# A change to a kernel

A Trainium2 kernel in raw Bass. Each change is traced through the code before it is run; then its result is given, and at the end why.

## The inputs

From the reference program:

~~~python
D_MODEL = 1024
BATCH = 1
SEQ = 2048
DEPTH = 1
DEC_BATCH = 8
DEC_SEQ = 8
PAST_LEN = 4096
PAGE_SIZE = 128
SSM_WIDTH = D_MODEL // 2
SSM_GROUP = 16
N_SSM_GROUPS = SSM_WIDTH // SSM_GROUP
SSM_STATE = 64
ATTN_WIDTH = D_MODEL - SSM_WIDTH
HEAD_DIM = 64
N_HEADS = ATTN_WIDTH // HEAD_DIM
N_KV_HEADS = 2
GQA = N_HEADS // N_KV_HEADS
KV_WIDTH = N_KV_HEADS * HEAD_DIM
IN_WIDTH = SSM_WIDTH + ATTN_WIDTH + 2 * KV_WIDTH
WINDOW = 128
BLOCK = 128
NUM_BUCKETS = 32
MAX_DISTANCE = 128
N_EXPERT_GROUPS = 4
EXPERTS_PER_GROUP = 4
N_EXPERTS = N_EXPERT_GROUPS * EXPERTS_PER_GROUP
TOP_K = 2
D_EXPERT = 256
N_MOD = 6
EPS = 1e-6
NEG_INF = -1e30
kernel_name = "hymba_s5_swa_sink_hmoe_decode_step"
~~~

The reference program's inputs, by name, type and shape:

~~~text
x_prompt: float32 [1, 2048, 1024]
x_sample: float32 [8, 8, 1024]
cache_k: float32 [1, 8, 128, 2, 64]
cache_v: float32 [1, 8, 128, 2, 64]
state_ssm_re: float32 [1, 8, 32, 64]
state_ssm_im: float32 [1, 8, 32, 64]
c_prompt: float32 [1, 1024]
c_sample: float32 [8, 1024]
rel_bias_table: float32 [32, 8]
w_ada: float32 [1, 1024, 6144]
b_ada: float32 [1, 6144]
g_pre_mix: float32 [1, 1024]
g_post_mix: float32 [1, 1024]
g_pre_ffn: float32 [1, 1024]
g_post_ffn: float32 [1, 1024]
w_in: float32 [1, 1024, 1280]
ssm_lam_re: float32 [1, 32, 64]
ssm_lam_im: float32 [1, 32, 64]
ssm_log_dt: float32 [1, 32]
ssm_b_re: float32 [1, 32, 64, 16]
ssm_b_im: float32 [1, 32, 64, 16]
ssm_c_re: float32 [1, 32, 16, 64]
ssm_c_im: float32 [1, 32, 16, 64]
ssm_d: float32 [1, 512]
w_glu: float32 [1, 512, 512]
b_glu: float32 [1, 512]
attn_sinks: float32 [1, 8]
g_ssm_out: float32 [1, 512]
g_attn_out: float32 [1, 512]
w_out: float32 [1, 1024, 1024]
w_group_router: float32 [1, 1024, 4]
b_group_router: float32 [1, 4]
w_expert_router: float32 [1, 1024, 4, 4]
b_expert_router: float32 [1, 4, 4]
w_exp_gate: float32 [1, 16, 1024, 256]
w_exp_up: float32 [1, 16, 1024, 256]
w_exp_down: float32 [1, 16, 256, 1024]
~~~

## The kernel

This version passes the check below. Parts that the changes do not touch are left out, as marked.

~~~python
import math
from contextlib import ExitStack
import numpy as np
import concourse.bass as bass
from concourse import mybir
F32 = mybir.dt.float32
F32R = mybir.dt.float32r
BF16 = mybir.dt.bfloat16
I32 = mybir.dt.int32
U32 = mybir.dt.uint32
ALU = mybir.AluOpType
ACT = mybir.ActivationFunctionType
AX = mybir.AxisListType
P = 128
D = 1024
# ... lines 16 to 20 left out
NT = NPT + 1
# ... lines 22 to 27 left out
NG, GC, NST = 32, 16, 64
L = 8
NCH = SEQ // L
WIN = 128
NBUCKET = 32
NH, NKV, GQ = 8, 2, 4
NE, EPG, NEG_ = 16, 4, 4
DE = 256
EPS = 1e-6
MASKED = -1e30
class Semaphores:
# ... lines 39 to 42 left out
    def get(self, name):
        self.held.append(self.nc.alloc_semaphore(name=name))
# ... lines 45 to 62 left out
    def sem(self, name):
        return self.top.get(f"{self.tag}_{name}")
# ... lines 65 to 68 left out
        self.area, self.at = area, at
        own = lambda name, a, shape: nc.alloc_sbuf_tensor_at(f"route_{name}", shape, F32, offset=at + a * D * 4)
        self.wgu, self.wd, self.o = own("wgu", 0, [P, 12 * D]), own("wd", 12, [P, 6 * D]), own("o", 18, [P, 2, D])
# ... lines 72 to 78 left out
        self.rc, self.before = (s.stack.enter_context(s.nc.sbuf_tensor(f"route_{n}", [P, w], F32, side="right")) for n, w in (("rc", RCW), ("before", P)))
# ... lines 80 to 87 left out
        self.eng, self.sem, self.base, self.n = eng, sem, 0, 0
# ... lines 89 to 95 left out
def three_products(nc, out, hi, lo, w_hi, w_lo, first, final):
    nc.tensor.matmul(out, hi, w_hi, start=first, stop=False)
    nc.tensor.matmul(out, hi, w_lo, start=False, stop=False)
    return nc.tensor.matmul(out, lo, w_hi, start=False, stop=final)
# ... lines 100 to 124 left out
def front(nc, T, top, cT):
    with Stage(nc, top, "fr") as s:
# ... lines 127 to 131 left out
        hi, lo = (hl[:, :, n, :].rearrange("p b (k n) -> p b k n", k=KD) for n in range(2))
# ... lines 133 to 150 left out
        st = s.sb("st", [P, 4, 4])
# ... lines 152 to 175 left out
        stored = [s.sem("st_even"), s.sem("st_odd")]
# ... lines 177 to 276 left out
        def _(pool):
# ... lines 278 to 284 left out
            for h in range(2):
                at = 64 + 32 * h
# ... lines 287 to 324 left out
        def _(act):
# ... lines 326 to 356 left out
            def out(t):
                act.wait_ge(rstd_ready, t + 2 if t else 1)
                if t:
                    act.wait_ge(stored[(t + 1) % 2], (t + 1) // 2 * 16)
                for c, (c0, n) in enumerate(cols):
                    act.wait_ge(mm_done, t * 3 + c + 1)
                    A(proj[:, (t + 1) % 2, c0:c0 + n], ps_m[:, c, 0:n], ACT.Copy, scale=st[:, (t + 1 if t else 0) % 4, 3:4]).then_inc(out_a, 1)
# ... lines 364 to 383 left out
            def split(k):
                act.wait_ge(w_in[k], 16)
                A(whi[:, k, :], raw[k], ACT.Copy, scale=gcol[:, k:k + 1]).then_inc(rounded, 1)
# ... lines 387 to 537 left out
        def _(dve):
# ... lines 539 to 666 left out
            def power_tables():
                up, down = slice(0, NST), slice(NST, P)
# ... lines 669 to 825 left out
        self.loaded, self.masked, self.widened, self.done, self.moved = (s.sem(n) for n in ("tab_loaded", "masked", "widened", "bias_done", "bias_moved"))
# ... lines 827 to 902 left out
def s5(nc, T, top, cT, first, proj_stored):
    with Stage(nc, top, "s5") as s:
# ... lines 905 to 911 left out
        A, B = s.sb("A", [P, 2, NCH + DB]), s.sb("B", [P, 2, NCH])
# ... lines 913 to 923 left out
        turned, added, g_ready, a_ready, b_ready, h_ready = (s.sem(n) for n in ("turned", "added", "g_ready", "a_ready", "b_ready", "h_ready"))
# ... lines 925 to 1012 left out
            def out(g):
                act.wait_ge(y_done, g + 1)
                if g >= 2:
                    act.wait_ge(y_flipped, g - 1)
                C(yT[:, g % 2, :], ps_v[:, 0:NCH + DB], ACT.Copy).then_inc(yT_ready, 1)
# ... lines 1018 to 1126 left out
        def _(dve):
# ... lines 1128 to 1139 left out
            def scan(g):
# ... lines 1141 to 1150 left out
                vec.tensor_copy(ss[:, :, g:g + 1], ps_s[:, par, NCH:NCH + DB].unsqueeze(2)).then_inc(turned, 1)
                dve.wait_ge(turned, g * 3 + 3)
# ... lines 1153 to 1159 left out
                vec.tensor_tensor(A[:, par, 1:NCH], G[:, par, 0:NCH - 1], cos[:, 0:NCH - 1], ALU.mult).then_inc(a_ready, 1)
# ... lines 1161 to 1176 left out
            dve.wait_ge(turned, 3 * NG)
# ... lines 1178 to 1185 left out
RG = 32
PIECES = 4
class MixingWeights:
    def __init__(self, held, plan):
# ... lines 1190 to 1193 left out
        at = -(-held.nc.sbuf_base // 32) * 32
        area = sb("area", [P, 2 * (2 + KD), D], F32R)
        plan.place(held.nc, area, at)
        self.hi, self.lo = area[:, 0:2 + KD, :], area[:, 2 + KD:, :]
# ... lines 1198 to 1204 left out
        self.y, self.at, self.z2 = sb("y", [P, 2, SW]), sb("at", [P, 2, AW]), sb("z2", [P, 2, SW])
# ... lines 1206 to 1221 left out
    def split(self, nc, pool, T, first, early):
        first.results.all_stored(pool)
        nc.gpsimd.memset(self.w_rt[:, :, NR:], 0.0).then_inc(self.padded, 1)
        for r in range(3):
            load_sample_mod(pool, T, self.mod[:, 1, r, :], 2 + r, self.smods)
        self.load_raw(pool, T, 0)
        self.load_raw(pool, T, 1)
        early.clear()
        for k in range(2 + KD):
            pool.wait_ge(self.odd if k % 2 else self.even, (k // 2 + 1) * 16)
            nc.gpsimd.tensor_copy(self.hi[:, k, :], self.raw[:, k % 2, :]).then_inc(self.rounded, 1)
            pool.wait_ge(self.rounded, k + 1)
            for n in range(PIECES):
                c = slice(n * D // PIECES, (n + 1) * D // PIECES)
                last = nc.gpsimd.tensor_tensor(self.lo[:, k, c], self.raw[:, k % 2, c], self.hi[:, k, c].bitcast(F32), ALU.subtract)
            last.then_inc(self.rest, 1)
            pool.wait_ge(self.rest, k + 1)
            if k < KD:
                self.load_raw(pool, T, k + 2)
        self.load(pool, T)
        pool.wait_ge(self.smods, 3 * 2 * DB * 16)
        pool.wait_ge(self.rows_in, 10 * 16)
        pool.wait_ge(self.padded, 1)
# ... lines 1245 to 1257 left out
def attention(nc, T, top, mw, first, early, staging):
# ... lines 1259 to 1261 left out
    with Stage(nc, top, "at") as s:
# ... lines 1263 to 1268 left out
        nm, ds = s.sb("nm", [P, 2, NH]), s.sb("ds", [P, 2, NH])
# ... lines 1270 to 1277 left out
        ps_s, ps_q, ps_t, ps_o = s.ps("ps_s", [P, 4, 512]), s.ps("ps_q", [P, 512]), s.ps("ps_t", [P, 2, 512]), s.ps("ps_o", [P, 512])
        (in_even, in_odd, sunk, q_flipped, k_flipped, q_moved, k_moved, summed, o_moved, scored, biased, shifted, exped, es_ready, turned, pt_a, pt_v,
         attended, den, rden, o_out, st_even, st_odd) = (s.sem(n) for n in (
# ... lines 1281 to 1294 left out
        def _(sp):
# ... lines 1296 to 1325 left out
            for p in range(LASTP + 1):
# ... lines 1327 to 1329 left out
                if p == PRE_LOAD:
# ... lines 1331 to 1335 left out
                    for t in range(2):
                        sp.dma_start(mw.y[:, t, :], T["y"][t * P:(t + 1) * P, :]).then_inc(pre_in, 16)
                        sp.dma_start(mw.at[:, t, :], T["attn"][t * P:(t + 1) * P, :]).then_inc(pre_in, 16)
# ... lines 1339 to 1345 left out
        def _(act):
            A = nc.scalar.activation
            def queries(p):
# ... lines 1349 to 1355 left out
                else:
                    A(qT[:, ORDER[p] % 2, :, :].rearrange("p g n -> p (g n)"), ps_q[:, :], ACT.Copy, scale=-HD ** -0.5).then_inc(q_moved, 1)
            def sums(p):
                if ORDER[p] != "S":
                    act.wait_ge(summed, DONE[p])
                    A(oT[:, :], ps_o[:, :], ACT.Copy).then_inc(o_moved, 1)
            def exps(p, half, kv):
# ... lines 1363 to 1372 left out
                if half and kv:
                    act.wait_ge(shifted, p + 1)
                    A(es[:, p % 2, :], ds[:, p % 2, :], ACT.Exp).then_inc(es_ready, 1)
            def probs(p, half):
                act.wait_ge(turned, 2 * p + half + 1)
                if ORDER[p] == "S":
                    n = 2 * half
                    A(s_pn[:, n, :], ps_t[0:DT, 0, P:2 * P], ACT.Copy)
                    A(s_pc[:, n, :], ps_t[:, 0, 0:P], ACT.Copy).then_inc(pt_a, 1)
                else:
                    b0, h = blocks_of(ORDER[p])[0], HEADS[half][0]
                    A(pT[:, b0:, h:h + 2, :], ps_t[:, 0, :].rearrange("p (h k n) -> p k h n", h=2, k=2)[:, b0:, :, :], ACT.Copy).then_inc(pt_a, 1)
# ... lines 1385 to 1416 left out
        def _(dve):
# ... lines 1418 to 1425 left out
            def minima(p, half):
# ... lines 1427 to 1437 left out
                else:
                    k0 = WIN * blocks_of(ORDER[p])[0]
                    dve.wait_ge(sunk, 1)
                    for h in HEADS[half]:
                        at = h % 2 * 2 * WIN
# ... lines 1443 to 1445 left out
                if half:
                    n, from_ = (NB, s_sink) if ORDER[p] == "S" else (NH, sink)
                    dve.wait_ge(biased, 2 * p + 2)
                    vec.tensor_tensor(ds[:, p % 2, 0:n], from_[:, :], nm[:, p % 2, 0:n], ALU.add).then_inc(shifted, 1)
            def probs(p, half):
                dve.wait_ge(turned, 2 * p + half + 1)
# ... lines 1452 to 1464 left out
            def out(p):
                dve.wait_ge(rden, p + 1)
                dve.wait_ge(attended, p + 1)
                if ORDER[p] == "S":
                    for half, bank in enumerate((ps_o, ps_q)):
                        c = slice(half * NKV, (half + 1) * NKV)
                        last = vec.tensor_tensor(s_o[:, c, :, :].rearrange("p k b d -> p k (b d)"), bank[:, :].rearrange("p (k m) -> p k m", k=NKV),
                                                 rd[:, p % 2, c].unsqueeze(2).broadcast_to([P, NKV, 4 * HD]), ALU.mult)
                    last.then_inc(o_out, 1)
                else:
                    t = ORDER[p]
                    if t >= 2:
                        dve.wait_ge(tile_out[t % 2], t // 2 * 16)
                    vec.tensor_tensor(o[:, t % 2, :].rearrange("p (k g d) -> p k g d", k=NKV, g=GQ), ps_o[:, :].rearrange("p (g k d) -> p k g d", g=GQ, k=NKV),
                                      rd[:, p % 2, :].rearrange("p (k g) -> p k g", k=NKV).unsqueeze(3).broadcast_to([P, NKV, GQ, HD]), ALU.mult).then_inc(o_out, 1)
# ... lines 1480 to 1512 left out
        def _(pe):
# ... lines 1514 to 1544 left out
            def scores(p, half):
# ... lines 1546 to 1556 left out
                else:
                    t = ORDER[p]
                    k0 = WIN * blocks_of(t)[0]
                    for g in range(2):
                        for kv in range(NKV):
                            rows, h = slice(kv * HD, (kv + 1) * HD), kv * GQ + 2 * half + g
                            at = g * 2 * WIN
# ... lines 1564 to 1566 left out
            def turn(p, half):
# ... lines 1568 to 1577 left out
                else:
                    for n, h in enumerate(HEADS[half]):
                        for k in blocks_of(ORDER[p]):
                            at = (n % 2 * 2 + k) * P
                            last = nc.tensor.transpose(ps_t[:, n // 2, at:at + P], sc[:, p % 2, h, k * WIN:(k + 1) * WIN], ident[:, :])
                last.then_inc(turned, 1)
# ... lines 1584 to 1639 left out
def mixing(nc, T, top, m, lg, plan, ident):
    with Stage(nc, top, "mx") as s:
        w_rt, b_glu, g_s, g_a, mod = m.w_rt, m.b_glu, m.g_s, m.g_a, m.mod
        y, at, x = m.y, m.at, s.sb("x", [P, 2, D])
# ... lines 1644 to 1651 left out
        st = s.sb("st", [P, 2, 12])
# ... lines 1653 to 1657 left out
        S = {n: s.sem(n) for n in names}
# ... lines 1659 to 1665 left out
            def sem(self, name):
                return S[f"{name}_{'odd' if self.par else 'even'}"]
# ... lines 1668 to 1682 left out
        def _(sp):
            def load_ya(u):
                sp.wait_ge(S["hc_ready"], u.t - 1)
                if u.last:
                    sp.wait_ge(S["spread"], 2 * NH * 16)
                    for h in range(2):
                        rows = slice(h * NS, (h + 1) * NS)
                        sp.dma_start(y[rows, u.par, :], T["y"][SEQ:SEQ + NS, :]).then_inc(u.sem("in"), 16)
                        sp.dma_start(at[rows, u.par, :], T["attn"][SEQ:SEQ + NS, :]).then_inc(u.sem("in"), 16)
                else:
                    sp.dma_start(y[:, u.par, :].unsqueeze(1), yv[:, bass.ds(u.t, 1), :]).then_inc(u.sem("in"), 16)
                    sp.dma_start(at[:, u.par, :].unsqueeze(1), av[:, bass.ds(u.t, 1), :]).then_inc(u.sem("in"), 16)
            def load_x(u):
# ... lines 1696 to 1699 left out
                else:
                    sp.dma_start(x[:, u.par, :].unsqueeze(1), xp[:, bass.ds(u.t, 1), :]).then_inc(u.sem("x"), 16)
            def clear(t):
                sp.dma_start(accv[:, bass.ds(t, 1), :], zeros).then_inc(S["zeroed"], 16)
            def store(u):
                sp.wait_ge(S["hn_ready"], u.t + 1)
                sp.dma_start(x2v[:, bass.ds(u.t, 1), :], x[:, u.par, :].unsqueeze(1)).then_inc(u.sem("stx"), 16)
                sp.dma_start(hnv[:, bass.ds(u.t, 1), :], hn[:, u.par, :].unsqueeze(1)).then_inc(u.sem("sth"), 16)
# ... lines 1708 to 1743 left out
        def _(pool):
            nc.gpsimd.memset(half[:, :], -0.5).then_inc(S["halved"], 1)
            pool.wait_ge(S["halved"], 1)
            def power(u, src, col, n, scales, part, ready):
# ... lines 1748 to 1754 left out
                nc.gpsimd.tensor_tensor(a[:, col + n:col + 2 * n], a[:, col:col + n], half[:, 0:n], ALU.pow).then_inc(S[ready], 1)
# ... lines 1756 to 1769 left out
        def _(act):
# ... lines 1771 to 1777 left out
            def square_attn(u):
                A(j4[:, :], at[:, u.par, :], ACT.Square, accum_out=st[:, u.par, 5:6]).then_inc(S["ss5"], 1)
            def glu(u, following=None):
# ... lines 1781 to 1785 left out
                A(j3[:, :], o4[:, :], ACT.Square, accum_out=st[:, u.par, 4:5]).then_inc(S["ss34"], 1)
            def square_mix(u):
                act.wait_ge(S["mix_done"], u.t + 1)
                A(j1[:, :], ps_m[:, u.par, :], ACT.Square, accum_out=st[:, u.par, 0:1]).then_inc(S["ss1"], 1)
            def square_x2(u):
                act.wait_ge(S["x2_ready"], u.t + 1)
                A(j2[:, :], x[:, u.par, :], ACT.Square, accum_out=st[:, u.par, 2:3]).then_inc(S["ss2"], 1)
            def move(u, dst, flipped, moved):
                act.wait_ge(S[flipped], u.t + 1)
                A(dst[:, 0:4, :], ps_t[:, 0, :].rearrange("p (k n) -> p k n", k=4), ACT.Copy).then_inc(S[moved], 1)
            def round_z(u, hi=zT[:, :, :]):
                act.wait_ge(S["z_flipped"], u.t + 1)
                A(hi, ps_z[:, :].rearrange("p (k n) -> p k n", k=4), ACT.Copy).then_inc(S["z_hi"], 1)
            def parts(u):
                act.wait_ge(S["routed"], u.t + 1)
                A(lT[:, :], ps_g[:, 0:P], ACT.Copy).then_inc(S["part_moved"], 1)
            def round_h(u):
                act.wait_ge(S["h_flipped"], u.t + 1)
                for h in range(2):
                    A(hT[:, 4 * h:4 * h + 4, :], ps_t[:, h, :].rearrange("p (k n) -> p k n", k=4), ACT.Copy).then_inc(S["h_moved_a"], 1)
# ... lines 1806 to 1841 left out
            A(hnT[:, 0:4, :], ps_t[:, 0, :].rearrange("p (k n) -> p k n", k=4), ACT.Copy).then_inc(S["n_moved_a"], 1)
            parts(Tile(0, LAST))
        @blk.vector
        def _(dve):
# ... lines 1846 to 1854 left out
            def move_z(u, hi=zT[:, :, :], lo=z_lo[:, :, :]):
                dve.wait_ge(S["z_hi"], u.t + 1)
                vec.tensor_tensor(lo, ps_z[:, :].rearrange("p (k n) -> p k n", k=4), hi.bitcast(F32), ALU.subtract).then_inc(S["z_moved"], 1)
            def move_h(u):
                for h in range(2):
                    part = slice(4 * h, 4 * h + 4)
                    dve.wait_ge(S["h_moved_a"], u.t * 2 + h + 1)
                    vec.tensor_tensor(h_lo[:, part, :], ps_t[:, h, :].rearrange("p (k n) -> p k n", k=4), hT[:, part, :].bitcast(F32),
                                      ALU.subtract).then_inc(S["h_moved_v"], 1)
# ... lines 1864 to 1870 left out
            def norms(u):
                dve.wait_ge(S["r34"], u.t + 1)
                vec.scalar_tensor_tensor(hc[:, u.par, 0:SW], o4[:, :], st[:, u.par, 6:7], g_s[:, :], ALU.mult, ALU.mult)
                vec.scalar_tensor_tensor(hc[:, u.par, SW:], at[:, u.par, :], st[:, u.par, 7:8], g_a[:, :], ALU.mult, ALU.mult).then_inc(S["hc_ready"], 1)
            def residual(u):
                kind = 1 if u.last else 0
                dve.wait_ge(S["r1"], u.t + 1)
                vec.scalar_tensor_tensor(tmp[:, :], ps_m[:, u.par, :], st[:, u.par, 1:2], mod[:, kind, 0, :], ALU.mult, ALU.mult).then_inc(S["mix_used"], 1)
# ... lines 1879 to 1881 left out
            def modulated(u):
# ... lines 1883 to 1885 left out
                vec.scalar_tensor_tensor(hn[:, u.par, :], x[:, u.par, :], st[:, u.par, 3:4], mod[:, kind, 1, :], ALU.mult, ALU.mult).then_inc(S["hn_part"], 1)
                dve.wait_ge(S["hn_part"], u.t + 1)
                vec.tensor_tensor(hn[:, u.par, :], hn[:, u.par, :], mod[:, kind, 2, :], ALU.add).then_inc(S["hn_ready"], 1)
            def modulated_halves(u):
# ... lines 1890 to 1892 left out
                for h in range(2):
                    c = slice(h * 512, (h + 1) * 512)
                    vec.scalar_tensor_tensor(hn[:, u.par, c], x[:, u.par, c], st[:, u.par, 3:4], mod[:, kind, 1, c], ALU.mult, ALU.mult).then_inc(S["hn_part"], 1)
# ... lines 1896 to 1900 left out
            def logits(u):
                dve.wait_ge(S["folded"], u.t + 1)
                vec.tensor_tensor(lg[:, bass.ds(u.t, 1), :], ps_g[:, P:P + NR].unsqueeze(1), m.b_rt[:, :].unsqueeze(1), ALU.add).then_inc(S["lg_used"], 1)
# ... lines 1904 to 1946 left out
        def _(pe):
# ... lines 1948 to 1958 left out
            def glu(u, routed=None, meanwhile=None, hi=zT[:, :, :], lo=z_lo[:, :, :]):
# ... lines 1960 to 1963 left out
                for k in range(4):
                    if meanwhile and k == 1:
                        flip_z(meanwhile)
                    last = three_products(nc, ps_g[:, :], hi[:, k, :], lo[:, k, :], m.glu_hi[:, k, :], m.glu_lo[:, k, :], k == 0, k == 3)
# ... lines 1968 to 1971 left out
            def mix(u, c):
# ... lines 1973 to 1975 left out
                at_ = slice(c * 512, (c + 1) * 512)
                for k in range(KD):
                    last = three_products(nc, ps_m[:, u.par, at_], hT[:, k, :], h_lo[:, k, :], m.out_hi[:, k, at_], m.out_lo[:, k, at_],
# ... lines 1979 to 1986 left out
            def route(u):
# ... lines 1988 to 1990 left out
                for k in range(KD):
                    at = k % 4 * RG
                    last = nc.tensor.matmul(ps_g[at:at + RG, 0:P], w_rt[:, k, :], hnT[:, k, :], start=(k < 4), stop=(k >= 4))
# ... lines 1994 to 2025 left out
                last.then_inc(S["n_flipped" if h else "n_first"], 1)
            fold(Tile(0, LAST - 1))
            route(Tile(0, LAST))
            fold(Tile(0, LAST))
# ... lines 2030 to 2035 stand in the diff
assert (NE - 3) % NSL == 1 and (NE - 2) % NSL == 2 and (NE - 1) % NSL == 0
LAG = 3
AHEAD = 2
PARTS = 4
# ... lines 2040 to 2057 left out
def moe(nc, T, top, lg, plan_in):
    E16 = [P, NT, NE]
    with Stage(nc, top, "ex") as s:
        rc, before = plan_in.rc, plan_in.before
        at_hi = -(-nc.sbuf_base // 32) * 32
        w_hi, x2_kept = s.sb("w_hi", [P, 2, KD * 2 * DE], F32R), s.sb("x2", [P, NKEPT, D])
        wd_hi = s.sb("wd_hi", [P, 2, D], F32R)
# ... lines 2065 to 2069 left out
        A = s.sb("A", E16, BF16)
# ... lines 2071 to 2078 left out
        wgu, wd = plan_in.wgu, plan_in.wd
        x, xT, x_lo = s.sb("x", [P, U, D + 4]), s.sb("xT", [P, KD, P], F32R), s.sb("x_lo", [P, KD, P], F32R)
# ... lines 2081 to 2083 left out
        wd_lo, a_hi, a_lo = (s.sb(n, [P, 2, k], F32R) for n, k in (("wd_lo", D), ("a_hi", P), ("a_lo", P)))
        at_lo = -(-nc.sbuf_base // 32) * 32
        w_lo = s.sb("w_lo", [P, 2, KD * 2 * DE], F32R)
# ... lines 2087 to 2090 left out
        o, free = plan_in.o, s.sb("free", [16, 4])
        o_all, TE = o[:, :, :].rearrange("p n d -> p (n d)"), NT * NE
        OH, prod = (o_all[:, n * 2 * TE:(n + 1) * 2 * TE].rearrange("p (k t e) -> p k t e", k=2, e=NE) for n in range(2))
        hits = [o_all[:, a:a + NT * NTILE // 2].bitcast(BF16).rearrange("p (t n) -> p t n", n=NTILE) for a in (6 * TE, 2 * TE)]
        sumt, slot = o_all[:, 4 * TE:5 * TE].rearrange("p (e t) -> p e t", t=NT), o_all[:, 5 * TE:6 * TE].rearrange("p (t e) -> p t e", e=NE)
# ... lines 2096 to 2110 stand in the diff
        half = lambda n: slice(0, NT) if n == 0 else slice(NT, 2 * NT)
        blk = s.block()
        for n in range(U):
            for name in ("gu", "d", "x"):
                S[name, n] = s.sem(f"{name}{n}")
        for e in range(NSL):
# ... lines 2117 to 2119 left out
        for t in range(NKEPT, NT):
            S["x2", t] = s.sem(f"x2_{t}")
        HT = NTILE // 2
# ... lines 2123 to 2126 left out
        rows_of = lambda t: slice(0, NS) if t == LAST else slice(0, P)
        sem = lambda name, par: S[f"{name}_{'odd' if par else 'even'}"]
        gv, uv = (T[n].rearrange("a e (k p) f -> p (a e) k f", p=P) for n in ("w_exp_gate", "w_exp_up"))
        dv = T["w_exp_down"].rearrange("a e (k p) n -> p (a e) k n", p=P)
        gu_slots = wgu[:, :].rearrange("p (s k f) -> p s k f", s=NSL, k=KD)
        d_slots = wd[:, :].rearrange("p (s k f) -> p s k f", s=NSL, k=2)
        @blk.sync
        def _(sp):
            row5 = T["w_ada"][0, :, 5 * D:6 * D].rearrange("(k p) n -> p k n", p=P)
            for n in range(NSL):
# ... lines 2137 to 2139 left out
            sp.dma_start(wd[:, :].rearrange("p (k n) -> p k n", n=D), row5[:, 0:6, :]).then_inc(S["w5_in"], 16)
            sp.dma_start(c5, T["cT"].rearrange("p (k n) -> p k n", k=KD)).then_inc(S["w5_in"], 16)
            plan_in.load_first(sp, T, range(NSL - 1, NSL))
# ... lines 2143 to 2145 left out
            for e in range(NSL):
# ... lines 2147 to 2152 left out
            def expert(t):
                e = sp.value_load(plan[0:1, 0, bass.ds(t, 1)], min_val=0, max_val=NE - 1)
                fresh = sp.value_load(plan[0:1, 1, bass.ds(t, 1)], min_val=0, max_val=1)
                return e, fresh, sp.value_load(plan[0:1, 2, bass.ds(t, 1)], min_val=0, max_val=NSL - 1)
            def gate_up_weights(t, n):
                e, fresh, slot = expert(t)
                sp.wait_ge(S["w_split"], t * PARTS + PARTS)
                for half, view in enumerate((gv, uv)):
                    sp.dma_start(gu_slots[:, bass.ds(slot, 1), :, half * DE:(half + 1) * DE], view[:, bass.ds(e, 1), :, :], cond=fresh).then_inc(S["gu", n], 16)
            def down_weights(t, n):
                e, fresh, slot = expert(t)
                sp.wait_ge(S["d_done"], t + 1)
                sp.dma_start(d_slots[:, bass.ds(slot, 1), :, :], dv[:, bass.ds(e, 1), :, :], cond=fresh).then_inc(S["d", n], 16)
            for t in range(U):
                if t + AHEAD >= NSL:
                    gate_up_weights(t + AHEAD, (t + AHEAD) % U)
                if t >= NSL:
                    down_weights(t, t)
            store_row5()
            sp.wait_ge(S["out5"], 4 * 16)
            sp.dma_start(x2_kept[:, :, :], T["x2"][0:NKEPT * P, :].rearrange("(n p) d -> p n d", p=P)).then_inc(S["x2_in"], 16)
            with sp.Fori(1, NTILE // U - 1) as i:
# ... lines 2175 to 2182 stand in the diff
                for t in tiles:
                    load_x2(t)
            def load_x2_flipped(tile, t):
                sp.wait_ge(S["x_flipped"], tile + 1)
                load_x2(t)
            for n in range(U):
                t = NTILE - U + n
                if t + AHEAD < NTILE:
                    gate_up_weights(t + AHEAD, (n + AHEAD) % U)
                down_weights(t, n)
# ... lines 2193 to 2201 stand in the diff
                R = rows_of(t)
                sp.dma_start(f_of(t)[R, :], T["acc"][t * P:t * P + R.stop, :]).then_inc(S["f", t], 16)
            sp.wait_ge(S["gu_done"], NTILE - 1)
            for t in range(13, NT):
                load_x2(t)
            sp.wait_ge(S["d_done"], NSL + NTILE)
            sp.dma_start(G2[:, 0, :], mod_row(T, 5)).then_inc(S["G2_in"], 16)
            sp.wait_ge(S["st_even"], (HT + 1) * 16)
            sp.wait_ge(S["st_odd"], (HT + 1) * 16)
# ... lines 2211 to 2217 left out
        def _(pool):
            pool.dma_start(free[0:16, 0:2], T["rconst"][0:16, 0:2]).then_inc(S["st_even"], 16)
            pool.dma_start(free[0:16, 2:4], T["rconst"][0:16, 2:4]).then_inc(S["st_odd"], 16)
            nc.gpsimd.memset(x2_kept[:, 0, 0:512], 0.0).then_inc(S["cleared5"], 1)
            pool.wait_ge(S["cleared5"], 1)
            for a in range(4):
                q = slice(a * 256, (a + 1) * 256)
# ... lines 2225 to 2236 left out
            def gather(t):
                pool.indirect_dma_start(x[:, t % U, :], None, T["hn2"], bass.IndirectOffsetOnAxis(rows[:, t:t + 1], 0)).then_inc(S["x", t % U], 16)
            def store(t):
                pool.wait_ge(S["o_out_a"], t * 2 + 4)
                if t:
                    pool.wait_ge(sem("st", (t - 1) % 2), ((t - 1) // 2 + 2) * 16)
                pool.indirect_dma_start(T["acc"], bass.IndirectOffsetOnAxis(to[:, t:t + 1], 0), o[:, t % 2, :], None, compute_op=ALU.add).then_inc(sem("st", t % 2), 16)
# ... lines 2244 to 2258 left out
            pool.wait_ge(S["st_even"], (HT + 1) * 16)
            pool.wait_ge(S["st_odd"], (HT + 1) * 16)
            for n, t in enumerate(BY_POOL):
                pool.wait_ge(S["x2", t], 16)
                pool.wait_ge(S["gained"], n + 1)
                nc.gpsimd.tensor_tensor(f_of(t), f_of(t), x2_of(t), ALU.add).then_inc(S["y_pool"], 1)
        @blk.scalar
        def _(act):
            act.sem_inc(S["o_out_a"], 2)
# ... lines 2268 to 2272 left out
            def move_x(t):
                act.wait_ge(S["x_flipped"], t + 1)
                for h in range(2):
                    A(xT[:, 4 * h:4 * h + 4, :], ps_t[:, h, :].rearrange("p (k n) -> p k n", k=4), ACT.Copy).then_inc(S["x_moved_a"], 1)
            def round_w(t, par, parts, slot):
                for c in parts:
                    A(w_hi[:, par, c * PW:(c + 1) * PW], wgu[:, bass.ds(slot * (KD * 2 * DE) + c * PW, PW)], ACT.Copy).then_inc(S["w_rounded"], 1)
            def weights_of(t, n, q):
                act.wait_ge(S["gu", n], q * 32 + 32)
                return act.value_load(plan[0:1, 2, bass.ds(t, 1)], min_val=0, max_val=NSL - 1)
# ... lines 2283 to 2295 stand in the diff
                act.wait_ge(S["d_done"], t + NSL + 1)
                act.wait_ge(sem("st", par), q * 16 + 16)
                for c in range(2):
                    A(o[:, par, c * 512:(c + 1) * 512], ps_o[:, c * 512:(c + 1) * 512], ACT.Copy).then_inc(S["o_out_a"], 1)
# ... lines 2300 to 2304 left out
            for n in range(2):
                act.wait_ge(S["hit"], n + 1)
                if n == 0:
                    for t in range(NT):
                        last = A(Tq[:, t, 1, :], hits[0][:, t, :], ACT.Copy, scale=float(t))
                    last.then_inc(S["tiled"], 1)
                A(Tq[:, half(n), 0, :], hits[n], ACT.Copy, scale=C["q"]).then_inc(S["numbered"], 1)
            move_x(0)
            act.wait_ge(S["planned"], 1)
            for e in range(1, NSL):
                act.wait_ge(S["first_gu", e], 32)
            round_w(1, 1, range(PARTS), weights_of(1, 1, 0))
            gate(0, 0)
            move_x(1)
            round_w(2, 0, range(PARTS), weights_of(2, 2, 0))
            for e in range(NSL):
                act.wait_ge(S["first_d", e], 16)
            round_d(0, 0, 0, 0)
            move_a(0)
            def step(t, k, i, more=True):
                par = k % 2
                gate(t, par)
                move_x(t + 1)
                if more:
                    slot = weights_of(t + 2, (k + 2) % U, i + (k + 2) // U)
                    round_w(t + 2, par, range(PARTS // 2), slot)
                out(t - 1, 1 - par, i * (U // 2) + (k - 1) // 2)
                move_a(t)
                round_d(t, k % U, i + k // U, slot_of(t))
                if more:
                    round_w(t + 2, par, range(PARTS // 2, PARTS), slot)
            with act.Fori(0, NTILE // U - 1) as i:
                for k in range(1, U + 1):
# ... lines 2338 to 2348 stand in the diff
            act.wait_ge(S["x_moved_v"], 2 * NTILE)
            act.wait_ge(S["G2_in"], 16)
            A(ps_gain, G2[:, 0, :], ACT.Copy).then_inc(S["gain_moved"], 1)
            def root(t):
                R = rows_of(t)
                act.wait_ge(S["f", t], 16)
                A(junk[R, :], f_of(t)[R, :], ACT.Square, accum_out=norm[R, t, 0:1]).then_inc(S["summed"], 1)
                act.wait_ge(S["summed"], t + 1)
                A(norm[R, t, 1:2], norm[R, t, 0:1], ACT.Sqrt, scale=1.0 / D, bias=eps[R, :]).then_inc(S["rooted"], 1)
            def store_y(t):
# ... lines 2359 to 2363 left out
                act.dma_start(dst, f_of(t)[rows_of(t), :]).then_inc(S["y_out"], 16)
# ... lines 2365 to 2371 left out
        def _(dve):
            vec = nc.vector
            dve.sem_inc(S["w_split"], NSL * PARTS)
# ... lines 2375 to 2393 left out
            vec.tensor_tensor(ex[:, :, :], gl, over4(mg), ALU.subtract).then_inc(S["de"], 1)
# ... lines 2395 to 2401 left out
            vec.tensor_tensor(e2, m2, m1, ALU.subtract).then_inc(S["de"], 1)
            dve.wait_ge(S["de"], 2)
            tt(eq[:, :, :], ohg[:, :, :], over4(C["valid"]), ALU.mult)
            for k, oh in enumerate((oh1, oh2)):
# ... lines 2406 to 2424 left out
            tt(begin[:, :], end[:, :], nt[:, :], ALU.subtract)
            ts(begin[:, :], begin[:, :], float(P), None, ALU.mult, ALU.bypass)
            tt(sumt[:, :, :], sumt[:, :, :], counts, ALU.subtract)
            tt(sumt[:, :, :], sumt[:, :, :], begin[:, :].unsqueeze(2).broadcast_to([P, NE, NT]), ALU.add)
            tt(slot[:, :, :], sumt[:, :, :].rearrange("p e t -> p t e"), ps_r.rearrange("p (t e) -> p t e", t=NT), ALU.add)
            tt(prod[:, :, :, :], OH[:, :, :, :], slot[:, :, :].unsqueeze(1).broadcast_to([P, 2, NT, NE]), ALU.mult)
# ... lines 2431 to 2445 left out
            def split_w(t, par, parts, slot):
                for c in parts:
                    dve.wait_ge(S["w_rounded"], t * PARTS + c + 1)
                    vec.tensor_tensor(w_lo[:, par, c * PW:(c + 1) * PW], wgu[:, bass.ds(slot * (KD * 2 * DE) + c * PW, PW)],
                                      w_hi[:, par, c * PW:(c + 1) * PW].bitcast(F32), ALU.subtract).then_inc(S["w_split"], 1)
            split_w(0, 0, range(1), 0)
            dve.wait_ge(S["turned"], 1)
# ... lines 2453 to 2464 left out
            chain.mark(vec.scalar_tensor_tensor(fresh, expert, NSL - 0.5, fresh, ALU.is_gt, ALU.mult))
            ts(slot_w, expert, 1.0 / NSL, 0.5 / NSL - 0.5, ALU.mult, ALU.add)
            ts(slot_w, slot_w, MAGIC_R, None, ALU.add, ALU.bypass)
            ts(slot_w, slot_w, -MAGIC_R, None, ALU.add, ALU.bypass)
            chain.then(vec.scalar_tensor_tensor(slot_w, slot_w, -float(NSL), expert, ALU.mult, ALU.add))
            vec.tensor_copy(plan[:, :, :], et[:, :, :]).then_inc(S["planned"], 1)
            dve.wait_ge(S["planned"], 1)
            def move_x(t):
                for h in range(2):
                    part = slice(4 * h, 4 * h + 4)
# ... lines 2475 to 2486 stand in the diff
            def gate(t, n):
                par = n % 2
                dve.wait_ge(S["th_ready"], t + 1)
                vec.scalar_tensor_tensor(sg[:, :], th[:, :], 1.0, ps_h[:, par, 0:DE], ALU.add, ALU.mult).then_inc(S["sg_ready"], 1)
                dve.wait_ge(S["sg_ready"], t + 1)
                dve.wait_ge(S["wt_ready"], t + 1)
                vec.scalar_tensor_tensor(a[:, :], sg[:, :], wt[:, n:n + 1], ps_h[:, par, DE:], ALU.mult, ALU.mult).then_inc(S["a_ready"], 1)
            move_x(0)
            dve.wait_ge(S["mm5"], 1)
            split_w(1, 1, range(PARTS), slot_of(1))
            dve.wait_ge(S["consts5"], 8 * 16)
            vec.tensor_tensor(bias5, ps_h[:, 1, 0:256], bias5, ALU.add).then_inc(S["mod5"], 1)
            dve.wait_ge(S["mod5"], 1)
            vec.tensor_tensor(bias5, bias5, gain5, ALU.mult).then_inc(S["row5"], 1)
# ... lines 2501 to 2506 stand in the diff
                own = slot_of(t)
                gate(t, k % U)
                move_x(t + 1)
# ... lines 2510 to 2515 stand in the diff
            with dve.Fori(0, NTILE // U - 1) as i:
                for k in range(1, U + 1):
# ... lines 2518 to 2525 stand in the diff
                vec.reciprocal(norm[R, t, 2:3], norm[R, t, 1:2]).then_inc(S["rstd"], 1)
                dve.wait_ge(S["rstd"], t + 1)
                gain = G2[R, 1, :] if t == LAST else ps_gain
                if t in BY_POOL:
                    vec.scalar_tensor_tensor(f_of(t), f_of(t), norm[R, t, 2:3], gain, ALU.mult, ALU.mult).then_inc(S["gained"], 1)
                    return
                vec.scalar_tensor_tensor(ps_f[R, :], f_of(t)[R, :], norm[R, t, 2:3], gain, ALU.mult, ALU.mult).then_inc(S["g_ready"], 1)
                dve.wait_ge(S["g_ready"], BY_DVE.index(t) + 1)
                if t >= NKEPT:
                    dve.wait_ge(S["x2", t], 16)
                vec.tensor_tensor(f_of(t)[R, :], ps_f[R, :], x2_of(t)[R, :], ALU.add).then_inc(S["y_ready"], 1)
# ... lines 2537 to 2543 left out
        def _(pe):
            pe.sem_inc(S["d_done"], NSL)
# ... lines 2546 to 2555 left out
            last.then_inc(S["turned"], 1)
# ... lines 2557 to 2568 left out
            def gate_up(t, n):
                pe.wait_ge(S["x_moved_v"], t * 2 + 2)
                pe.wait_ge(S["w_split"], (t + NSL + 1) * PARTS)
                for k in range(KD):
                    at = slice(k * 2 * DE, (k + 1) * 2 * DE)
                    last = three_products(nc, ps_h[:, n % 2, :], xT[:, k, :], x_lo[:, k, :], w_hi[:, n % 2, at], w_lo[:, n % 2, at], k == 0, k == KD - 1)
                last.then_inc(S["gu_done"], 1)
            def flip_a(t):
                pe.wait_ge(S["a_ready"], t + 1)
# ... lines 2578 to 2593 stand in the diff
                    flip_x(t0 + k + 1, (k + 1) % U, i + (k + 1) // U)
                    down(t0 + k - 1)
                    flip_a(t0 + k)
            pe.wait_ge(S["ident_in"], 16)
            flip_x(0, 0, 0, True)
            gate_up(0, 0)
            flip_x(1, 1, 0)
            flip_a(0)
            pe.wait_ge(S["mod5"], 1)
            with pe.Fori(0, NTILE // U - 1) as i:
# ... lines 2604 to 2613 stand in the diff
    swap[q, (q + NST) % P] = 1
    hsel = np.zeros((NH, NKV, P), np.float32)
    for r in range(P):
        for kv in range(NKV):
            hsel[kv * GQ + r // DT % GQ, kv, r] = 1
    return {"ident": np.eye(P, dtype=np.float32), "swap": swap, "sgn": np.where(q < NST, 1, -1).astype(np.float32)[:, None],
            "onehot": bucket_onehot(), "hsel": hsel, "before": (q[:, None] < q[None, :]).astype(np.float32), "rconst": routing_constants(), "zeros": np.zeros((P, D), np.float32)}
SCRATCH = {"mods": ((1 + DB, 6, D), F32), "cT": ((P, KD * 32), F32), "proj": ((TOK, INW), F32), "rec": ((NG, P, RECW), F32),
           "hpre": ((P, NG * DB), F32), "r8": ((P, NG), F32), "y": ((TOK, SW), F32), "bias_rows": ((P, RB), F32),
           "attn": ((TOK, AW), F32), "attn_s": ((P, 2 * NKV * HD), F32), "x2": ((TOK, D), F32), "hn2": ((TOK, D + 4), F32), "acc": ((TOK + P, D), F32)}
# ... lines 2624 to 2669 left out
~~~

## The check

Each version is built for the chip and then run in the instruction-level simulator with its race detector on. The run must end, and the outputs must be finite and agree with the reference within bounds. A version can fail by a data race, a semaphore race, a deadlock, NaN or inf, wrong values, a read of memory that it has not written, or a refusal by the build. The simulator fills memory that was never written with NaN and refuses most reads of bytes that still belong to an earlier tile.

## Change 1, to the kernel above

~~~diff
--- before.py
+++ after.py
@@ -2030,6 +2030,7 @@
 PAIRS = 2 * (SEQ + NS)
 NTILE = (PAIRS + NE * (P - 1)) // P
 NSLOT = NTILE * P
+LAST_TILE = NTILE - 1
 NSL = 3
 U = 4
 NKEPT = 1
@@ -2096,15 +2097,18 @@
         ps_t, ps_h, ps_a, ps_o = s.ps("ps_t", [P, 2, 512]), s.ps("ps_h", [P, 2, 512]), s.ps("ps_a", [P, 512]), s.ps("ps_o", [P, D])
         G2 = wd[:, 4 * D:6 * D].rearrange("p (n d) -> p n d", d=D)
         spare_hi, spare_lo = (nc.alloc_sbuf_tensor_at(f"ex_spare{n}", [P, 8, D], F32, offset=at) for n, at in enumerate((at_hi, at_lo)))
-        x2_of = lambda t: x2_kept[:, t, :] if t < 1 else wgu[:, (t + 3) * D:(t + 4) * D] if t < 9 else x[:, t - 9, 0:D] if t < 13 else spare_hi[:, t - 13, :]
+        x2_of = lambda t: x2_kept[:, t, :] if t < 1 else wgu[:, (t + 3) * D:(t + 4) * D] if t < 9 else x[:, t - 9, 0:D] if t < 13 else spare_hi[:, t - 11, :] if t < 15 else spare_lo[:, t - 13, :]
         w5 = lambda k: wd[:, k * D:(k + 1) * D] if k < 6 else w5_rest[:, k - 6, :]
         bias5, gain5, c5 = x2_kept[:, 0, 0:256], x2_kept[:, 0, 256:512], x2_kept[:, 0, 512:768].rearrange("p (k n) -> p k n", k=KD)
+        last_hi, last_lo = (b[:, (NTILE - 2) % 2, 0:2 * D].rearrange("p (k n) -> p k n", k=2) for b in (w_hi, w_lo))
+        turned = xT
+        last_a = turned[:, 0:2, :], turned[:, 2:4, :]
         norm, eps = s.sb("norm", [P, NT, 3]), s.sb("eps", [P, 1])
-        f_of = lambda t: wgu[:, t * D:(t + 1) * D] if t < 4 else spare_hi[:, t, :] if t < 8 else spare_lo[:, t - 8, :] if t < 16 else wd[:, 2 * D:3 * D]
+        f_of = lambda t: wgu[:, t * D:(t + 1) * D] if t < 4 else spare_hi[:, t, :] if t < 8 else spare_hi[:, t - 8, :] if t < 10 else spare_lo[:, t - 10, :] if t < 12 else spare_lo[:, t - 8, :] if t < 16 else wd[:, 2 * D:3 * D]
         ps_gain, ps_f = (a[:, :, :].rearrange("p n d -> p (n d)") for a in (ps_t, ps_h))
         junk = wd[:, 3 * D:4 * D]
         names = ("x2_in G2_in G2_samples eps_set warm tailed hit tiled tiled_late numbered tail_out weighed wt_ready to_ready summed rooted rstd gained gain_moved y_pool g_ready y_ready y_out cleared5 consts5 w5_in mm5 mod5 row5 out5 ident_in step de exped hot counted planned matched turned rows_ready x_flipped x_moved_a x_moved_v w_rounded w_split d_rounded d_split a_split gu_done th_ready "
-                 "sg_ready a_ready a_flipped a_moved d_done o_out_a st_even st_odd").split()
+                 "sg_ready a_ready a_flipped a_moved d_first d_done o_out_a st_even st_odd").split()
         S = {n: s.sem(n) for n in names}
         ps_r, ps_c, ps_i = ps_o[:, 0:NT * NE], ps_o[:, 512:512 + NT * NE], ps_a[:, 0:2 * NTILE]
         C = {n: rc[:, a:a + w] for n, (a, w) in RC.items()}
@@ -2175,8 +2179,12 @@
                 for n in range(U):
                     gate_up_weights(i * U + n + AHEAD, (n + AHEAD) % U)
                     down_weights(i * U + n, n)
+            under_way = []
             def load_x2(t):
                 R = rows_of(t)
+                if len(under_way) >= 2:
+                    sp.wait_ge(S["x2", under_way[-2]], 16)
+                under_way.append(t)
                 sp.dma_start(x2_of(t)[R, :], T["x2"][t * P:t * P + R.stop, :]).then_inc(S["x2", t], 16)
             def load_x2_past(tile, tiles):
                 sp.wait_ge(S["w_split"], (tile + NSL + 1) * PARTS)
@@ -2193,9 +2201,8 @@
                 if n == 1:
                     load_x2_past(NTILE - 3, range(1, 5))
                     load_x2_flipped(NTILE - 4, 9)
-                if n == 2:
-                    load_x2_past(NTILE - 2, range(5, 9))
-                    load_x2_flipped(NTILE - 3, 10)
+            load_x2_past(NTILE - 2, range(5, 9))
+            load_x2_flipped(NTILE - 3, 10)
             load_x2_flipped(NTILE - 2, 11)
             load_x2_flipped(NTILE - 1, 12)
             def load_f(t):
@@ -2283,13 +2290,13 @@
             def gate(t, par):
                 act.wait_ge(S["gu_done"], t + 1)
                 A(th[:, :], ps_h[:, par, 0:DE], ACT.Tanh, scale=0.5).then_inc(S["th_ready"], 1)
-            def move_a(t):
+            def move_a(t, a_hi=a_hi):
                 act.wait_ge(S["a_flipped"], t + 1)
                 A(a_hi[:, :, :], ps_a[:, 0:2 * P].rearrange("p (k n) -> p k n", k=2), ACT.Copy, scale=0.5).then_inc(S["a_moved"], 1)
-            def round_d(t, n, q, slot):
+            def round_d(t, n, q, slot, hi=wd_hi):
                 act.wait_ge(S["d", n], q * 16 + 16)
                 for k in range(2):
-                    A(wd_hi[:, k, :], wd[:, bass.ds(slot * (2 * D) + k * D, D)], ACT.Copy).then_inc(S["d_rounded"], 1)
+                    A(hi[:, k, :], wd[:, bass.ds(slot * (2 * D) + k * D, D)], ACT.Copy).then_inc(S["d_rounded"], 1)
             def slot_of(t):
                 return act.value_load(plan[0:1, 2, bass.ds(t, 1)], min_val=0, max_val=NSL - 1)
             def out(t, par, q):
@@ -2338,11 +2345,14 @@
                     step(i * U + k, k, i)
             for k in range(1, U - 1):
                 step(NTILE - U + k, k, NTILE // U - 1, k == 1)
-            gate(NTILE - 1, 1)
+            round_d(LAST_TILE, U - 1, NTILE // U - 1, slot_of(LAST_TILE), last_hi)
+            gate(LAST_TILE, 1)
+            move_a(LAST_TILE, last_a[0])
             out(NTILE - 2, 0, HT - 1)
-            move_a(NTILE - 1)
-            round_d(NTILE - 1, U - 1, NTILE // U - 1, slot_of(NTILE - 1))
-            out(NTILE - 1, 1, HT - 1)
+            act.wait_ge(sem("st", 1), (HT - 1) * 16 + 16)
+            for c, done in enumerate(((S["d_first"], 1), (S["d_done"], LAST_TILE + NSL + 1))):
+                act.wait_ge(*done)
+                A(o[:, 1, c * 512:(c + 1) * 512], ps_o[:, c * 512:(c + 1) * 512], ACT.Copy).then_inc(S["o_out_a"], 1)
             act.wait_ge(S["eps_set"], 1)
             A(norm[:, 0, 1:2], eps[:, :], ACT.Sqrt).then_inc(S["warm"], 1)
             act.wait_ge(S["warm"], 1)
@@ -2475,12 +2485,13 @@
                     dve.wait_ge(S["x_moved_a"], t * 2 + h + 1)
                     vec.tensor_tensor(x_lo[:, part, :], ps_t[:, h, :].rearrange("p (k n) -> p k n", k=4), xT[:, part, :].bitcast(F32),
                                       ALU.subtract).then_inc(S["x_moved_v"], 1)
-            def split_d(t, slot):
+            def split_a(t, a_hi=a_hi, a_lo=a_lo):
                 dve.wait_ge(S["a_moved"], t + 1)
                 vec.scalar_tensor_tensor(a_lo[:, :, :], ps_a[:, 0:2 * P].rearrange("p (k n) -> p k n", k=2), 0.5, a_hi[:, :, :].bitcast(F32), ALU.mult, ALU.subtract).then_inc(S["a_split"], 1)
+            def split_d(t, slot, hi=wd_hi, lo=wd_lo):
                 for k in range(2):
                     dve.wait_ge(S["d_rounded"], t * 2 + k + 1)
-                    vec.tensor_tensor(wd_lo[:, k, :], wd[:, bass.ds(slot * (2 * D) + k * D, D)], wd_hi[:, k, :].bitcast(F32), ALU.subtract).then_inc(S["d_split"], 1)
+                    vec.tensor_tensor(lo[:, k, :], wd[:, bass.ds(slot * (2 * D) + k * D, D)], hi[:, k, :].bitcast(F32), ALU.subtract).then_inc(S["d_split"], 1)
             def slot_of(t):
                 return dve.value_load(plan[0:1, 2, bass.ds(t, 1)], min_val=0, max_val=NSL - 1)
             split_w(0, 0, range(1, PARTS), 0)
@@ -2501,6 +2512,7 @@
             gate(0, 0)
             move_x(1)
             split_w(2, 0, range(PARTS), slot_of(2))
+            split_a(0)
             split_d(0, slot_of(0))
             def step(t, k, i, more=True):
                 par = k % 2
@@ -2510,6 +2522,7 @@
                 if more:
                     slot = slot_of(t + 2)
                     split_w(t + 2, par, range(PARTS // 2), slot)
+                split_a(t)
                 split_d(t, own)
                 if more:
                     split_w(t + 2, par, range(PARTS // 2, PARTS), slot)
@@ -2518,8 +2531,9 @@
                     step(i * U + k, k, i)
             for k in range(1, U - 1):
                 step(NTILE - U + k, k, NTILE // U - 1, k == 1)
-            gate(NTILE - 1, U - 1)
-            split_d(NTILE - 1, slot_of(NTILE - 1))
+            split_d(LAST_TILE, slot_of(LAST_TILE), last_hi, last_lo)
+            gate(LAST_TILE, U - 1)
+            split_a(LAST_TILE, *last_a)
             def finish(t):
                 R = rows_of(t)
                 dve.wait_ge(S["rooted"], t + 1)
@@ -2578,16 +2592,20 @@
                 for k in range(2):
                     last = nc.tensor.transpose(ps_a[:, k * P:(k + 1) * P], a[:, k * P:(k + 1) * P], ident[:, :])
                 last.then_inc(S["a_flipped"], 1)
-            def down(t):
+            def down_half(t, c, hi=wd_hi, lo=wd_lo, a_hi=a_hi, a_lo=a_lo):
+                at = slice(c * 512, (c + 1) * 512)
+                pe.wait_ge(S["o_out_a"], t * 2 + c + 1)
+                for k in range(2):
+                    last = three_products(nc, ps_o[:, at], a_hi[:, k, :], a_lo[:, k, :], hi[:, k, at], lo[:, k, at], k == 0, k == 1)
+                return last
+            def ready(t):
                 pe.wait_ge(S["a_moved"], t + 1)
                 pe.wait_ge(S["a_split"], t + 1)
                 pe.wait_ge(S["d_split"], t * 2 + 2)
-                for c in range(2):
-                    at = slice(c * 512, (c + 1) * 512)
-                    pe.wait_ge(S["o_out_a"], t * 2 + c + 1)
-                    for k in range(2):
-                        last = three_products(nc, ps_o[:, at], a_hi[:, k, :], a_lo[:, k, :], wd_hi[:, k, at], wd_lo[:, k, at], k == 0, k == 1)
-                last.then_inc(S["d_done"], 1)
+            def down(t):
+                ready(t)
+                down_half(t, 0)
+                down_half(t, 1).then_inc(S["d_done"], 1)
             def steps(t0, i, n):
                 for k in range(1, n + 1):
                     gate_up(t0 + k, k % U)
@@ -2604,10 +2622,14 @@
                 steps(i * U, i, U)
             last_i = NTILE // U - 1
             steps(NTILE - U, last_i, U - 2)
-            gate_up(NTILE - 1, U - 1)
-            down(NTILE - 2)
-            flip_a(NTILE - 1)
-            down(NTILE - 1)
+            gate_up(LAST_TILE, U - 1)
+            ready(NTILE - 2)
+            down_half(NTILE - 2, 0)
+            flip_a(LAST_TILE)
+            down_half(NTILE - 2, 1).then_inc(S["d_done"], 1)
+            ready(LAST_TILE)
+            down_half(LAST_TILE, 0, last_hi, last_lo, *last_a).then_inc(S["d_first"], 1)
+            down_half(LAST_TILE, 1, last_hi, last_lo, *last_a).then_inc(S["d_done"], 1)
 def constants():
     q = np.arange(P)
     swap = np.zeros((P, P), np.float32)
~~~

### Trace

1. Hunks in order.
 - Constants: `LAST_TILE = NTILE - 1`.
 - Layout: `x2_of` for t 13..16 and `f_of` for t 8..15 move inside `spare_hi`/`spare_lo`. New views `last_hi`, `last_lo` lie on `w_hi`, `w_lo`, and `last_a` lies on `xT`. New semaphore `d_first`.
 - SP: `load_x2` throttles through `under_way`; x2 loads 5..8 and 10 move after `down_weights(47)`.
 - Scalar: `move_a` and `round_d` take targets; the tail is reordered; the last `out` is split into two waits.
 - Vector: `split_d` is divided into `split_a` and `split_d`; the last tile's `split_d` precedes its gate.
 - PE: `down` is divided into `ready` and `down_half`; the tail puts `flip_a(LAST_TILE)` between the halves of tile 46.

2. Numbers. NS is 64 and PAIRS is 2*(2048+64) = 4224. NTILE = (4224+2032)//128 = 48, LAST_TILE = 47, NT = 17, HT = 24, and the last i is 11. Initial values are `d_done` 3, `o_out_a` 2, `w_split` 12.

3. Layout. `w_hi` is 2 x 4096 fp32 columns = 8 D, so `spare_hi[0:4]` is parity 0 and `[4:8]` is parity 1; `spare_lo` covers `w_lo` likewise. `last_hi` takes `(48-2)%2` = parity 0, columns 0:2048, which is `spare_hi[0:2]`; `last_lo` is `spare_lo[0:2]`. x2 13,14 map to `spare_hi[2],[3]` and x2 15,16 to `spare_lo[2],[3]`. f 4..7 map to `spare_hi[4..7]`, f 8,9 to `spare_hi[0],[1]`, f 10,11 to `spare_lo[0],[1]`, f 12..15 to `spare_lo[4..7]`. No two live tenants share a D block. In `wgu`, f 0..3 and x2 1..8 (blocks 4..11) are unchanged.

4. Do the x2 13..16 loads overwrite weights in use? They follow `sp.wait_ge(S["gu_done"], NTILE - 1)` = 47, so gate_up(46), the last reader of parity 0, is complete. Their blocks 2,3 are disjoint from `last_hi`/`last_lo` in blocks 0,1. Closed by that wait.

5. Do f 8..11 overwrite the last down weights? The f loads stand after `sp.wait_ge(S["d_done"], NSL + NTILE)` = 51. PE posts the 51st on `down_half(LAST_TILE, 1, ...)`, the last reader of both views. Vector's read of `last_hi` ends before `d_split` 96, for which PE waited. Lines 2211 to 2217 are left out, but they follow this wait.

6. Is `last_hi` written while gate_up(46) still reads it? The scalar engine's `step(46)` runs `gate(46)`, waiting `gu_done` >= 47, before `round_d(LAST_TILE, ...)`. `last_lo` is written by vector after `d_rounded` >= 95, which the scalar engine posts after the same wait. `split_w(46)`'s reads of `w_hi` parity 0 precede gate_up(46) through `w_split`. There is no later round_w, since `more` is false for k = 2. Ordered.

7. Is `wd` for tile 47 present when `round_d(47)` is hoisted? It waits S["d",3] >= 11*16+16 = 192, which is the twelfth DMA on n = 3. That DMA waits `d_done` >= 48, meaning down(44) is complete, and no x2 load for n == 2 stands before it any longer. It does not depend on the scalar tail. `wd_hi` and `wd_lo` are untouched, so down(46) may still be reading them.

8. `xT` as `last_a`. `move_a(47, xT[:,0:2])` follows `gate(47)`, `gu_done` >= 48, so gate_up(47), the last PE reader, is complete. Vector's read of `xT` in `move_x(47)` precedes `x_moved_v` 96, for which gate_up(47) waited. `split_a` writes `xT[:,2:4]` after `a_moved` 48. Shapes are [P,2,P] in F32R, the same as `a_hi`. The x2 loads 9..12 use `x`, not `xT`. Closed.

9. `ps_a`. flip_a(47) overwrites it after `ready(46)` has waited `a_moved` 47 and `a_split` 47, so both readers of tile 46 are finished. The `a` buffer: vector gate(47) waits `th_ready` 48, behind `gu_done` 48, which PE posts after flip_a(46). The Trainium skill's TensorE page says matmuls start and complete in program order, so flip_a(46) has finished reading `a`. `th`: scalar gate(47) comes after move_a(46), whose `a_flipped` 47 rests on vector's `a_ready` 47.

10. Do the split halves corrupt `ps_o`? Each half fills one 2 KiB bank and closes its own group (start at k == 0, stop at k == 1). `flip_a(47)` between them writes the bank of `ps_a`. `down_half(46,0)` needs `o_out_a` 93 = 2+90+1, given by out(45) c=0; half 1 needs 94. `down_half(47,0)` needs 95, given by out(46) c=0; half 1 needs 96. The scalar engine then reads bank 0 on `d_first` 1, while PE may write only bank 1. The PSUM page's bank rule is met.

11. Deadlock walk of the tail. Scalar: round_d(47) needs SP only. gate(47) needs gate_up(47). move_a(47) needs flip_a(47). flip_a(47) needs `ready(46)`, `o_out_a` 93 and `a_ready` 48. Vector reaches gate(47) after split_d(47), which needs `d_rounded` 96, already posted. out(46) needs `d_done` 50, posted by half 1 of tile 46, whose `o_out_a` 94 is present since step(46). `ready(47)` needs `a_moved` 48, `a_split` 48 and `d_split` 96, none behind out(46). Then out(46) releases both halves of 47. There is no cycle.

12. Stores. `sem("st", 1)` >= 384 = 16 initial + 23 odd stores (1..45), the count the old call gave with q = 23. The final `o_out_a` is 2+96 = 98, what store(47) needs (47*2+4). `st` rises in order, since each store waits for the one before.

13. Vector's ordinary steps. `split_a(t)` then `split_d(t)` follow the old instruction order, so `wd_lo` and `a_lo` keep the `a_moved` wait in front. That wait sits behind out(t-1)'s `d_done` wait on the scalar engine. Tile 0 has `split_a(0)` added before `split_d(0)`. `a_split` totals 48.

14. SP throttle. `load_x2` gets t >= 1 in every visible call, and S["x2", t] exists for 1..16. The sequence is 1..4, 9, 5..8, 10, 11, 12, 13..16. Each added wait names a load already issued on this queue, so it finishes by itself. x2 5..8 still wait `w_split` 200; x2 10 waits `x_flipped` 46. No awaited event depends on x2 5..8 or x2 10 before the final stage.

15. Build. The default arguments bind outer tensors, and `*last_a` supplies `a_hi, a_lo` after `last_hi, last_lo`. The views keep F32R, and the subtractions bitcast to F32 as before. No SBUF is added. One semaphore is added; the total cannot be formed because the held ones are partly left out. `turned` is a new Python name in `moe`; whether a left-out line there also uses it cannot be seen, and the printed lines of `moe` use it only for `last_a`.

16. Weighing. No fault was met. The riskiest new access is the scalar write of `last_hi` over parity 0 of `w_hi`, closed by `act.wait_ge(S["gu_done"], t + 1)` in `gate(46)`. Next is the early `ps_o` read on `d_first`, closed by its separate bank. The forecast is that the version passes; what remains is the semaphore total and the left-out lines.

Verdict before the run: it passes the check (chance of passing: 88 in 100).

### Result

The version passed the check. It also gave the right result on a Trainium2 chip.

## Why change 1 passed

A near version failed with a data race:

~~~text
RaceCondition: Single-core race (core 0)
WRITE(ex_a_hi) without proper synchronization with prior op READ(ex_a_hi) which is PE instruction #6334, but this WRITE is only synchronized with PE instructions through #6332.
Prior Instruction I-13484 :  PE Matmult out=[dt.float32@ex_ps_o_set+512:[[1024, 128], [1, 512]]] in=[dt.float32r@ex_wd_lo_set+512:[[2048, 128], [1, 512]], dt.float32r@ex_a_hi_set:[[256, 128], [1, 128]]] start_tensor_calc=False stop_tensor_calc=False tile_size=(128, 128) tile_position=(0, 0) 
[cut]
~~~

From that version to this one:

~~~diff
--- before.py
+++ after.py
@@ -2102,4 +2102,6 @@
         bias5, gain5, c5 = x2_kept[:, 0, 0:256], x2_kept[:, 0, 256:512], x2_kept[:, 0, 512:768].rearrange("p (k n) -> p k n", k=KD)
         last_hi, last_lo = (b[:, (NTILE - 2) % 2, 0:2 * D].rearrange("p (k n) -> p k n", k=2) for b in (w_hi, w_lo))
+        turned = xT
+        last_a = turned[:, 0:2, :], turned[:, 2:4, :]
         norm, eps = s.sb("norm", [P, NT, 3]), s.sb("eps", [P, 1])
         f_of = lambda t: wgu[:, t * D:(t + 1) * D] if t < 4 else spare_hi[:, t, :] if t < 8 else spare_hi[:, t - 8, :] if t < 10 else spare_lo[:, t - 10, :] if t < 12 else spare_lo[:, t - 8, :] if t < 16 else wd[:, 2 * D:3 * D]
@@ -2289,5 +2291,5 @@
                 act.wait_ge(S["gu_done"], t + 1)
                 A(th[:, :], ps_h[:, par, 0:DE], ACT.Tanh, scale=0.5).then_inc(S["th_ready"], 1)
-            def move_a(t):
+            def move_a(t, a_hi=a_hi):
                 act.wait_ge(S["a_flipped"], t + 1)
                 A(a_hi[:, :, :], ps_a[:, 0:2 * P].rearrange("p (k n) -> p k n", k=2), ACT.Copy, scale=0.5).then_inc(S["a_moved"], 1)
@@ -2346,5 +2348,5 @@
             round_d(LAST_TILE, U - 1, NTILE // U - 1, slot_of(LAST_TILE), last_hi)
             gate(LAST_TILE, 1)
-            move_a(LAST_TILE)
+            move_a(LAST_TILE, last_a[0])
             out(NTILE - 2, 0, HT - 1)
             act.wait_ge(sem("st", 1), (HT - 1) * 16 + 16)
@@ -2484,5 +2486,5 @@
                     vec.tensor_tensor(x_lo[:, part, :], ps_t[:, h, :].rearrange("p (k n) -> p k n", k=4), xT[:, part, :].bitcast(F32),
                                       ALU.subtract).then_inc(S["x_moved_v"], 1)
-            def split_a(t):
+            def split_a(t, a_hi=a_hi, a_lo=a_lo):
                 dve.wait_ge(S["a_moved"], t + 1)
                 vec.scalar_tensor_tensor(a_lo[:, :, :], ps_a[:, 0:2 * P].rearrange("p (k n) -> p k n", k=2), 0.5, a_hi[:, :, :].bitcast(F32), ALU.mult, ALU.subtract).then_inc(S["a_split"], 1)
@@ -2532,5 +2534,5 @@
             split_d(LAST_TILE, slot_of(LAST_TILE), last_hi, last_lo)
             gate(LAST_TILE, U - 1)
-            split_a(LAST_TILE)
+            split_a(LAST_TILE, *last_a)
             def finish(t):
                 R = rows_of(t)
@@ -2591,5 +2593,5 @@
                     last = nc.tensor.transpose(ps_a[:, k * P:(k + 1) * P], a[:, k * P:(k + 1) * P], ident[:, :])
                 last.then_inc(S["a_flipped"], 1)
-            def down_half(t, c, hi=wd_hi, lo=wd_lo):
+            def down_half(t, c, hi=wd_hi, lo=wd_lo, a_hi=a_hi, a_lo=a_lo):
                 at = slice(c * 512, (c + 1) * 512)
                 pe.wait_ge(S["o_out_a"], t * 2 + c + 1)
@@ -2627,6 +2629,6 @@
             down_half(NTILE - 2, 1).then_inc(S["d_done"], 1)
             ready(LAST_TILE)
-            down_half(LAST_TILE, 0, last_hi, last_lo).then_inc(S["d_first"], 1)
-            down_half(LAST_TILE, 1, last_hi, last_lo).then_inc(S["d_done"], 1)
+            down_half(LAST_TILE, 0, last_hi, last_lo, *last_a).then_inc(S["d_first"], 1)
+            down_half(LAST_TILE, 1, last_hi, last_lo, *last_a).then_inc(S["d_done"], 1)
 def constants():
     q = np.arange(P)
~~~

The easiest place to break is the end of the PE queue. `flip_a(LAST_TILE)` now stands before `down_half(NTILE - 2, 1)`, and the scalar engine runs `move_a` for tile 47 before `out(NTILE - 2, ...)`. `a_flipped` 48 therefore releases that move while the second half of tile 46 may still read `a_hi`.

The protection is `last_a = turned[:, 0:2, :], turned[:, 2:4, :]` on `xT`, passed in `move_a(LAST_TILE, last_a[0])` and `split_a(LAST_TILE, *last_a)`. The last PE reader of `xT` is gate_up(47), which is behind `gu_done` 48 in the scalar gate.

The near version called `move_a(LAST_TILE)` into `a_hi`. Its message names `WRITE(ex_a_hi)` against a PE matmul reading `ex_a_hi_set` and `ex_wd_lo_set+512` and writing `ex_ps_o_set+512`. That is the `hi, w_lo` product for k = 0 in half 1, by the code that of tile 46. The write is synchronized only through #6332, likely the transpose that posts `a_flipped`; the reader is #6334. `split_a(LAST_TILE)` into `a_lo` had the same gap by the code, not run as a separate message.

The rule comes from the code and the message: a semaphore posted by `flip_a` covers PE work up to it, not the matmuls queued after it.

The trace in hindsight. The forecast was right. Step 8 decided it: it placed tile 47's halves in `xT` and ordered both writes after gate_up(47). Step 7 noted that down(46) may still read `wd_hi` and `wd_lo`, but no step said that the same holds for `a_hi` and `a_lo`, which is why the new target is needed. Step 16 ranked `last_hi` as riskiest, while the near run failed on `a_hi`.

Step 1 is false in "`f_of` for t 8..15 move": only t 8..11 move; 12..15 stay at `spare_lo[:, t - 8, :]`, blocks 4..7, as step 3 has them.

The pass settles step 15's doubts over the semaphore total and the name `turned`. Step 5 left lines 2211 to 2217 unseen and rested on the `d_done` wait of 51.

To carry over. When a producer step is hoisted between two halves of the consumer of the previous tile, check each buffer that its semaphore releases for overwriting, operands as well as the accumulator, against the half still queued behind it.
